# A change to a kernel

A Trainium2 kernel in Tile for eight cores. Each change is traced through the code before it is run; then its result is given, and at the end why.

## The inputs

From the reference program:

~~~python
D_MODEL = 1024
BATCH = 1
SEQ = 1024
DEPTH = 2
N_A_LAYERS = DEPTH // 2
N_B_LAYERS = DEPTH - N_A_LAYERS
RET_HEADS = 4
RET_QK_DIM = 256
RET_V_DIM = 512
RET_WIDTH = RET_HEADS * RET_V_DIM
RET_QK_WIDTH = RET_HEADS * RET_QK_DIM
RET_CHUNK = 128
ROPE_BASE = 10000.0
SB_HEADS = 8
SB_QK_DIM = 128
SB_V_DIM = 256
SB_QK_WIDTH = SB_HEADS * SB_QK_DIM
SB_WIDTH = SB_HEADS * SB_V_DIM
SB_BLOCK = 128
EPS = 1e-6
kernel_name = "yoco_retention_stickbreaking_hybrid"
_drawn_inputs = setup_float32
def setup_float32(seed: int = 0) -> dict:
    key = jax.random.key(0)
    ks = jax.random.split(key, 12)
    d = D_MODEL
    ret_in_cols = 2 * RET_QK_WIDTH + 2 * RET_WIDTH
    sb_in_cols = SB_QK_WIDTH + SB_WIDTH
    kv_cols = SB_QK_WIDTH + SB_WIDTH
    def gain(k, shape):
        return 1.0 + 0.02 * jax.random.normal(k, shape, jnp.float32)
    def dense(k, shape, fan_in):
        return jax.random.normal(k, shape, jnp.float32) * (fan_in ** -0.5)
    return {
        "x": jax.random.normal(ks[0], (BATCH, SEQ, d), jnp.float32),
        "ret_norm_pre": gain(ks[1], (N_A_LAYERS, d)),
        "ret_w_in": dense(ks[2], (N_A_LAYERS, d, ret_in_cols), d),
        "ret_w_out": dense(ks[3], (N_A_LAYERS, RET_WIDTH, d), RET_WIDTH),
        "ret_norm_post": gain(ks[4], (N_A_LAYERS, d)),
        "kv_norm": gain(ks[5], (d,)),
        "w_kv": dense(ks[6], (d, kv_cols), d),
        "sb_norm_pre": gain(ks[7], (N_B_LAYERS, d)),
        "sb_w_in": dense(ks[8], (N_B_LAYERS, d, sb_in_cols), d),
        "sb_w_out": dense(ks[9], (N_B_LAYERS, SB_WIDTH, d), SB_WIDTH),
        "sb_norm_post": gain(ks[10], (N_B_LAYERS, d)),
    }
def setup_float32(seed=0):
    import zlib
    import numpy as np
    out = dict(_drawn_inputs(seed))
    spreads = {}
    factors = {'ret_norm_post': 3.309, 'kv_norm': 4.223, 'sb_norm_pre': 4.375, 'sb_norm_post': 5.052}
    for name, (base, spread) in spreads.items():
        noise = np.random.default_rng([zlib.crc32(name.encode()), seed]).standard_normal(out[name].shape)
        drawn = base * np.exp(spread * noise) if base else spread * noise
        out[name] = __import__('jax').numpy.asarray(drawn.astype(out[name].dtype))
    for name, factor in factors.items():
        out[name] = (out[name] * factor).astype(out[name].dtype)
    return out
def setup_inputs():
    return {k: jnp.asarray(v).astype(jnp.bfloat16) for k, v in setup_float32(0).items()}
~~~

## The kernel

This version passes the check below. Parts that the changes do not touch are left out, as marked.

~~~python
import math
import numpy as np
import concourse.bass as bass
from concourse import mybir
from concourse.libnrt import (
    TRN2_NUM_CORES_PER_NODE,
    PhysicalAddress,
    get_dma_mask_from_physical,
    logical_to_physical_core_id,
)
from concourse.kernels.custom_comms.operand import DstId, remote_transfer
AF = mybir.ActivationFunctionType
ALU = mybir.AluOpType
BF = mybir.dt.bfloat16
F32 = mybir.dt.float32
F16 = mybir.dt.float16
ET = mybir.EngineType
GROUPS = [list(range(8))]
EPS = 1e-6
def _h(a):
    return np.ascontiguousarray(a).astype(np.float16)
def input_shard_spec():
    return {}
def p2p(arm, sem, moves):
    c = arm.logical % 8
    me = arm.pa.phys
    todo = []
    for n, (d, src, dst) in enumerate(moves(c)):
        to = logical_to_physical_core_id(arm.logical - c + d, arm.node_id_4, trn_type="TRN2")
        todo.append((bin(get_dma_mask_from_physical(me, to)).count("1"), n, to, src, dst))
    each = 16 // len(todo)
    if sum(t[0] < 16 for t in todo) * each > 8:
        each //= 2
    taken, out = 0, []
    for _, _, to, src, dst in sorted(todo, key=lambda t: t[:2]):
        free = get_dma_mask_from_physical(me, to) & ~taken
        mask = sum(1 << e for e in [e for e in range(16) if free >> e & 1][:each])
        taken |= mask
        pa = PhysicalAddress.from_phys(to)
        out.append(remote_transfer(dst_ids=[DstId(rid=pa.rid, pnc=pa.pnc)], dma_engine_mask=mask, remote_sem=sem, src=src, dst=dst))
    return out
def kernel(tc, ins, outs):
    nc = tc.nc
    x_d = ins["x"][0]
    w_in = ins["ret_w_in"][0].rearrange("(k p) n -> p k n", p=128)
    w_out = ins["ret_w_out"][0].rearrange("(k p) n -> p k n", p=128)
    w_kv = ins["w_kv"].rearrange("(k p) n -> p k n", p=128)
    s_in = ins["sb_w_in"][0].rearrange("(k p) n -> p k n", p=128)
    inv = (1.0 / (10000.0 ** (np.arange(128, dtype=np.float32) / 128.0))).astype(np.float32)
    eye = np.eye(128, dtype=np.float32)
    jj, ii = np.meshgrid(np.arange(128), np.arange(128), indexing="ij")
    sb_mask = np.where(ii >= jj, -60000.0, 0.0)
    pick = np.zeros((128, 240), np.float32)
    pick[np.arange(128), 112 + np.arange(128) % 16] = 1.0
    pick2 = np.zeros((128, 192), np.float32)
    pick2[np.arange(128), 64 + np.arange(128) % 64] = 1.0
    cst_d = nc.inline_tensor(_h(np.concatenate([eye, sb_mask, pick, pick2], 1)), name="c_cst")
    tab = np.zeros((8, 128, 4, 512), np.float32)
    for c in range(8):
        par, hd = c >> 1 & 1, 2 * (c >> 2) + (c & 1)
        pos = (128 * (2 * np.arange(4)[:, None] + par) + np.arange(128)[None, :]).reshape(-1)
        ang = inv[:, None] * pos[None, :].astype(np.float32)
        tab[c, :, 0] = 0.25 * np.cos(ang)
        tab[c, :, 1] = 0.25 * np.sin(ang)
        lg = np.log1p(-(2.0 ** (-5.0 - hd)))
        for n, shift in enumerate((0, 128 * (2 * par - 1))):
            dd = (256 * np.arange(4)[:, None] + shift + np.arange(128)[None, :]).reshape(1, -1) - np.arange(128)[:, None]
            tab[c, :, 2 + n] = np.where(dd >= 0, np.exp(lg * np.maximum(dd, 0)), 0.0)
    tab_d = nc.inline_tensor(_h(tab), name="c_tab")
# ... lines 70 to 72 left out
    with (
# ... lines 74 to 79 left out
        tc.psum_pool(name="tp", bufs=3) as tpp,
        tc.manual_schedule(engines={ET.PE, ET.DVE, ET.Activation, ET.Pool, ET.SP}),
    ):
        def mm_tile():
            return mmp.tile([128, 512], F32, name="mm")
        def tp_tile(dt=F16):
            return tpp.tile([128, 8, 128], dt, name="tp", tag="tp")
        cst = cp.tile([128, 688], F16, name="cst")
        nc.scalar.dma_start(out=cst[:], in_=cst_d[:, :])
        ident, smask, pick, pick2 = cst[:, 0:128], cst[:, 128:256], cst[:, 256:496], cst[:, 496:688]
        gr = [cp.tile([8 * n, 128], BF, name=f"gr{n}") for n in (1, 2)]
        nc.scalar.dma_start(out=gr[0][:], in_=ins["ret_norm_pre"][0].rearrange("(a p) -> a p", p=128))
        x_sb = bigp.tile([128, 4, 1024], BF, name="x_sb", tag="big")
        xT = bigp.tile([128, 8, 512], F16, name="xT", tag="big")
        wqk = bigp.tile([128, 2, 8, 256], BF, name="wqk", tag="big")
        for b in range(4):
            nc.sync.dma_start(out=x_sb[:, b, :], in_=x_d[bass.ds(par * 128 + 256 * b, 128), :])
            if b > 1:
                k = slice(4 * (b - 2), 4 * (b - 2) + 4)
# ... lines 99 to 101 left out
        wv = bigp.tile([128, 8, 512], BF, name="wv", tag="big")
        for k in (slice(0, 4), slice(4, 8)):
            nc.sync.dma_start(out=wv[:, k], in_=w_in[:, k, bass.ds(hd * 512 + 2048, 512)])
        tab = wp.tile([128, 4, 512], F16, name="tab")
        nc.sync.dma_start(out=tab[:], in_=tab_d[bass.ds(pid, 1)][0])
        nc.sync.dma_start(out=wqk[:, 0], in_=w_in[:, :, bass.ds(hd * 256, 256)])
        wg = bigp.tile([128, 8, 512], BF, name="wg", tag="big")
        nc.sync.dma_start(out=wg[:], in_=w_in[:, :, bass.ds(hd * 512 + 4096, 512)])
        x_own = wp.tile([128, 2, 512], BF, name="x_own")
# ... lines 111 to 113 left out
        wo = bigp.tile([128, 4, 1024], BF, name="wo", tag="big")
        nc.sync.dma_start(out=wo[:], in_=w_out[:, bass.ds(hd * 4, 4), :])
        ress = [wp.tile([128, 4, 1024], BF, name=f"res{a}") for a in range(2)]
        for a in range(2):
            nc.gpsimd.memset(ress[a][:], 0.0)
        mhalf = cp.tile([128, 8], F32, name="mhalf")
        nc.vector.memset(mhalf[:], -0.5)
        zeros = cp.tile([128, 1], F32, name="zeros")
        nc.vector.memset(zeros[:], 0.0)
        ones = cp.tile([128, 128], F16, name="ones")
        nc.vector.memset(ones[:], 1.0)
        def rsqrt(dst, mean, n=1):
            tmp = sp.tile([128, 8], F32, name="rs_tmp")
            nc.vector.tensor_scalar(tmp[:, 0:n], mean, EPS, None, op0=ALU.add)
            nc.gpsimd.tensor_tensor(dst, tmp[:, 0:n], mhalf[:, 0:n], op=ALU.pow)
        g2 = cp.tile([128, 128], F32, name="g2")
        for cc in range(2):
            nc.gpsimd.tensor_copy(g2[:, 64 * cc:64 * cc + 64], pick2[:, 64:128])
        g16 = cp.tile([128, 8, 16], F32, name="g16")
        nc.gpsimd.tensor_copy(g16[:], pick[:, 112:128].unsqueeze(1).to_broadcast([128, 8, 16]))
        def row_sums(st, n, parts=2):
            ps = tpp.tile([128, 512], F32, name="st", tag="tp")
            nc.tensor.matmul(ps[:, 0:n], lhsT=g2[:] if parts == 2 else g16[:].rearrange("p a b -> p (a b)"), rhs=st, start=True, stop=True)
            return ps[:, 0:n]
        wrm = rp.tile([128, 512], BF, name="wrm", tag="r00")
        nc.vector.memset(wrm[:], 0.0)
        wps = mm_tile()
        for _ in range(7):
            nc.tensor.matmul(wps[:], lhsT=wrm[:, 0:128], rhs=wrm[:], start=True, stop=True)
        identb = cp.tile([128, 128], BF, name="identb")
        nc.vector.tensor_copy(identb[:], ident)
        id32 = cp.tile([16, 16], F32, name="id32")
        nc.vector.tensor_copy(id32[:], cst[0:16, 0:16])
        gT = cp.tile([128, 24], F32, name="gT")
        def gain(n):
            rows, at = 8 * n + 8, 8 * n
            grh = cp.tile([rows, 128], F32, name=f"grh{n}")
            (nc.gpsimd if n else nc.vector).tensor_copy(grh[:], gr[n][:])
            gps = mm_tile()
            nc.tensor.matmul(gps[:, 0:rows], lhsT=grh[:], rhs=id32[0:rows, 0:rows], start=True, stop=True)
            nc.vector.tensor_copy(gT[:, at:at + rows], gps[:, 0:rows])
        gain(0)
        ssq = cp.tile([128, 4], F32, name="ssq")
        rx = cp.tile([128, 4], F32, name="rx")
        def x_square(b, eng):
            if eng == "act":
                junk = rp.tile([128, 1024], F16, name="junk")
                nc.scalar.activation(junk[:], x_sb[:, b, :], AF.Square, scale=1.0 / 32, accum_out=ssq[:, b:b + 1])
            else:
                t2 = rp.tile([128, 1024], F16, name="junkd", tag="t2")
                nc.vector.tensor_tensor_reduce(out=t2[:], in0=x_sb[:, b, :], in1=x_sb[:, b, :], scale=1.0 / 1024, scalar=0.0, op0=ALU.mult, op1=ALU.add, accum_out=ssq[:, b:b + 1])
        def x_transpose(b):
            s = slice(b * 128, (b + 1) * 128)
            tp = tp_tile(BF)
            for k in range(8):
                nc.tensor.transpose(tp[:, k, :], x_sb[:, b, k * 128:(k + 1) * 128], identb[:])
            nc.vector.tensor_tensor(xT[:, 0:5, s], tp[:, 0:5], gT[:, 0:5].unsqueeze(2).to_broadcast([128, 5, 128]), op=ALU.mult)
            for k in range(5, 8):
                nc.scalar.activation(xT[:, k, s], tp[:, k, :], AF.Copy, scale=gT[:, k:k + 1])
        def proj(n, ps, m, s=slice(0, 512), ks=range(8)):
            for k in ks:
                nc.tensor.matmul(ps[m][:, s], lhsT=wqk[:, n, k, m * 128:(m + 1) * 128], rhs=xT[:, k, s], start=(k == 0), stop=(k == 7))
        def rope(dst, ps):
            parts = []
            for m in range(2):
                for f in range(2):
                    a = rp.tile([128, 512], F16, name=f"r{m}{f}")
                    nc.vector.tensor_tensor(a[:], ps[m][:], csr[:, f, :], op=ALU.mult)
                    parts.append(a)
            nc.vector.tensor_tensor(dst[:, 0, :], parts[0][:], parts[3][:], op=ALU.subtract)
            nc.vector.tensor_tensor(dst[:, 1, :], parts[1][:], parts[2][:], op=ALU.add)
# ... lines 185 to 197 left out
        kT = [wp.tile([128, 2, 512], F16, name=f"kT{n}", tag=f"kT{n}") for n in range(2)]
        vS = [wp.tile([128, 4, 512], F16, name=f"vS{n}", tag=f"vS{n}") for n in range(2)]
        qT = wp.tile([128, 2, 512], F16, name="qT", tag="qT")
        def v_proj(b):
            ps = mm_tile()
            for k in range(8):
                nc.tensor.matmul(ps[:], lhsT=xT[:, k, b * 128:(b + 1) * 128], rhs=wv[:, k, :], start=(k == 0), stop=(k == 7))
            nc.scalar.activation(vS[0][:, b, :], ps[:], AF.Copy, scale=rx[:, b:b + 1])
        rsqrt(rx[:], ssq[:], 4)
        diag = wp.tile([128, 4, 128], F16, name="diag", tag="ysA")
# ... lines 208 to 212 left out
        csr = wp.tile([128, 2, 512], F32, name="csr", tag="csr")
# ... lines 214 to 218 left out
        with tc.collective(replica_groups=GROUPS, shared_outs=[kT[1][:], vS[1][:]], sems=3) as cc:
# ... lines 220 to 223 left out
            for n, t in enumerate((kT, vS)):
                cc.wait_inc(cc.sems[n], 16, acquire=[t[1][:]])
            cc.wait_inc(cc.sems[2], passed.remote_sem_inc(), acquire=[kT[1][:]])
        wkv = bigp.tile([128, 8, 512], BF, name="wkv", tag="big")
        nc.gpsimd.memset(wkv[0:1, 0, 0:1], 0.0)
# ... lines 229 to 231 left out
        wg2 = wp.tile([128, 8, 256], BF, name="wg2")
        nc.sync.dma_start(out=wg2[:], in_=s_in[:, :, bass.ds(pid * 256 + 1024, 256)])
        gpost = cp.tile([128, 512], BF, name="gpost")
        for cc in range(2):
            nc.sync.dma_start(out=gpost[64 * cc:64 * cc + 64, :], in_=ins["ret_norm_post"][0:1, cc * 512:(cc + 1) * 512].to_broadcast([64, 512]))
        wo2 = wp.tile([128, 2, 1024], BF, name="wo2")
        nc.sync.dma_start(out=wo2[:], in_=ins["sb_w_out"][0][bass.ds(pid * 256, 256), :].rearrange("(k p) n -> p k n", p=128))
        gpost2 = cp.tile([128, 512], BF, name="gpost2")
        for cc in range(2):
            nc.sync.dma_start(out=gpost2[64 * cc:64 * cc + 64, :], in_=ins["sb_norm_post"][0:1, cc * 512:(cc + 1) * 512].to_broadcast([64, 512]))
        gpost8 = cp.tile([128, 128], BF, name="gpost8")
        for u in range(8):
            nc.sync.dma_start(out=gpost8[16 * u:16 * u + 16, :], in_=ins["sb_norm_post"][0:1, u * 128:(u + 1) * 128].to_broadcast([16, 128]))
        own_sq = cp.tile([128, 2], F32, name="own_sq")
        for a in range(2):
            junk = rp.tile([128, 512], F16, name="junk5", tag="junk")
            nc.scalar.activation(junk[:], x_own[:, a], AF.Square, scale=1.0 / 32, accum_out=own_sq[:, a:a + 1])
        own_ssq = cp.tile([128, 2], F32, name="own_ssq")
        own_r = cp.tile([128, 2], F32, name="own_r")
        own_inv = cp.tile([128, 2], F32, name="own_inv")
        xu = wp.tile([128, 2, 512], F16, name="xu")
        sg = wp.tile([128, 4, 512], F16, name="sg", tag="sg")
        def gate_a(b, hook=None):
            ps = mm_tile()
            for k in range(8):
                nc.tensor.matmul(ps[:], lhsT=xT[:, k, b * 128:(b + 1) * 128], rhs=wg[:, k, :], start=(k == 0), stop=(k == 7))
                if hook and k == 4:
                    hook()
            nc.scalar.activation(sg[:, b, :], ps[:], AF.Silu, scale=rx[:, b:b + 1])
        qps = [mm_tile() for _ in range(2)]
        for m in range(2):
            proj(0, qps, m)
        rope(qT, qps)
        wkv_h = wkv[:].bitcast(F16)
        wg2_h = wg2[:].bitcast(F16)
        gate_a(0)
        gain(1)
        for k in range(8):
            nc.scalar.activation(wkv_h[:, k, 0:128], wkv[:, k, 0:128], AF.Copy, scale=gT[:, 16 + k:17 + k])
        ST = [[wp.tile([128, (4 - j) * 128], F16, name=f"ST{n}{j}") for j in range(4)] for n in range(2)]
        for j in range(4):
            for n in range(2):
                ps = mm_tile()
                W = (4 - j) * 128
                for m in range(2):
                    nc.tensor.matmul(ps[:, 0:W], lhsT=kT[n][:, m, j * 128:(j + 1) * 128], rhs=qT[:, m, j * 128:512], start=(m == 0), stop=(m == 1))
                nc.vector.tensor_tensor(ST[n][j][:], ps[:, 0:W], tab[:, 2 + n, 0:W], op=ALU.mult)
        ogs, ogTs, gn, mvs, rstd = {}, {}, {}, {}, {}
        def retain(b):
            ps = mm_tile()
            for j in range(b + 1):
                for n in range(2):
                    nc.tensor.matmul(ps[:], lhsT=ST[n][j][:, (b - j) * 128:(b - j + 1) * 128], rhs=vS[n][:, j, :], start=(j + n == 0), stop=(j == b and n == 1))
            gn[b] = ps
        def gn_stats(b):
            st = sp.tile([128, 6], F32, name="st")
            mvs[b] = sp.tile([128, 2], F32, name="mv")
            nc.vector.bn_stats(st[:], gn[b][:])
            nc.vector.bn_aggr(mvs[b][:], st[:])
        def gn_gate(b):
            mv = mvs[b]
            ogs[b] = rp.tile([128, 512], F16, name="og", tag="r01")
            nc.vector.scalar_tensor_tensor(ogs[b][:], gn[b][:], mv[:, 0:1], sg[:, b, :], op0=ALU.subtract, op1=ALU.mult)
            rstd[b] = sp.tile([128, 1], F32, name="rstd")
            rsqrt(rstd[b][:], mv[:, 1:2])
        ysn = [wp.tile([128, 2, 1024], F16, name=f"ysn{a}", tag=("ysA", "ysB")[a]) for a in range(2)]
        def og_transpose(b):
            tp = tp_tile()
            for k in range(4):
                nc.tensor.transpose(tp[:, k, :], ogs[b][:, k * 128:(k + 1) * 128], ident)
            ogTs[b] = rp.tile([128, 4, 128], F16, name="ogT", tag="r10")
            nc.scalar.copy(ogTs[b][:], tp[:, 0:4, :])
        def out_a(b, c):
            ps = mm_tile()
            for k in range(4):
                nc.tensor.matmul(ps[:], lhsT=ogTs[b][:, k, :], rhs=wo[:, k, c * 512:(c + 1) * 512], start=(k == 0), stop=(k == 3))
            o = ysn[b // 2][:, b % 2, c * 512:(c + 1) * 512]
            if c or b > 1:
                nc.scalar.activation(o, ps[:], AF.Copy, scale=rstd[b][:])
            else:
                nc.vector.tensor_scalar(o, ps[:], rstd[b][:], None, op0=ALU.mult)
        yb = bigp.tile([128, 2, 2, 1024], F16, name="yb", tag="big")
        uA = [bigp.tile([128, 8, 512], F16, name=f"uA{a}", tag="big") for a in range(2)]
        yg = wp.tile([128, 2, 512], F16, name="yg", tag="yg")
        h1 = wp.tile([128, 2, 512], F32, name="h1", tag="h1")
        uTs = [wp.tile([128, 8, 64], F16, name=f"uT{a}") for a in range(2)]
        def send_rows(cc, sem, a):
            def moves(c):
                h, pr = 2 * (c >> 2) + (c & 1), c >> 1 & 1
                at = 64 * (h & 1)
                return [(4 * u + 2 * pr + s, ysn[a][64 * s:64 * s + 64, u], yb[at:at + 64, a, h >> 1]) for u in range(2) for s in range(2)]
            for arm in tc.SwitchCoreId([ET.Pool], n=TRN2_NUM_CORES_PER_NODE):
                cc.remote_dma_fused(p2p(arm, sem.sem, moves))
        st3s, rys = {}, {}
        def h_sum(a):
            ps = mm_tile()
            for u in range(2):
                for cc in range(2):
                    nc.tensor.matmul(ps[64 * cc:64 * cc + 64, :], lhsT=pick2[:, 64:128], rhs=yb[:, a, u, cc * 512:(cc + 1) * 512], start=(u == 0), stop=(u == 1))
            st3s[a] = st3 = cp.tile([128, 3], F32, name=f"st3{a}")
            nc.vector.tensor_tensor(yg[:, a], ps[:], gpost[:], op=ALU.mult)
            junk = rp.tile([128, 512], F16, name="junk5", tag="junk")
            nc.scalar.activation(junk[:], ps[:], AF.Square, scale=1.0 / 32, accum_out=st3[:, 0:1])
            j2 = rp.tile([128, 512], F16, name="j2", tag="r11")
            nc.vector.tensor_tensor_reduce(out=j2[:], in0=yg[:, a], in1=x_own[:, a], scale=2.0 / 1024, scalar=0.0, op0=ALU.mult, op1=ALU.add, accum_out=st3[:, 1:2])
            junk = rp.tile([128, 512], F16, name="junk5", tag="junk")
            nc.scalar.activation(junk[:], yg[:, a], AF.Square, scale=1.0 / 32, accum_out=st3[:, 2:3])
        def h_norm(a, hook1=None, hook2=None):
            ps = row_sums(st3s[a][:], 3)
            rys[a] = ry = cp.tile([128, 1], F32, name=f"ry{a}")
            sm = sp.tile([128, 3], F32, name="sm")
            nc.vector.tensor_copy(sm[:], ps)
            rsqrt(ry[:], sm[:, 0:1])
            if hook1:
                hook1()
            hs = sp.tile([128, 2], F32, name="hs")
            nc.vector.tensor_scalar(hs[:, 0:1], sm[:, 2:3], ry[:], sm[:, 1:2], op0=ALU.mult, op1=ALU.add)
            nc.vector.tensor_scalar(hs[:, 1:2], hs[:, 0:1], ry[:], own_ssq[:, a:a + 1], op0=ALU.mult, op1=ALU.add)
            rh = sp.tile([128, 1], F32, name="rh")
            rsqrt(rh[:], hs[:, 1:2])
            if hook2:
                hook2()
            return rh
        def h_transpose(a, rh):
            dg = rp.tile([128, 2, 128], F16, name="dg")
            nc.vector.tensor_scalar(dg[:, 0, :], ident, rh[:], own_inv[:, a:a + 1], op0=ALU.mult, op1=ALU.mult)
            nc.vector.tensor_scalar(dg[:, 1, :], ident, rh[:], rys[a][:], op0=ALU.mult, op1=ALU.mult)
            ps = mm_tile()
            for k in range(4):
                b = slice(k * 128, (k + 1) * 128)
                nc.tensor.matmul(ps[:, b], lhsT=xu[:, a, b], rhs=dg[:, 0, :], start=True, stop=False)
                nc.tensor.matmul(ps[:, b], lhsT=yg[:, a, b], rhs=dg[:, 1, :], start=False, stop=True)
            halves = ps[:].rearrange("p (k c t) -> p c k t", k=4, c=2)
            for g in range(2):
                ev = nc.scalar.copy if g or a else nc.vector.tensor_copy
                ev(uTs[a][:, 4 * g:4 * g + 4, :], halves[:, g])
        def h_rows(a):
            nc.vector.scalar_tensor_tensor(h1[:, a], yg[:, a], rys[a][:], x_own[:, a], op0=ALU.mult, op1=ALU.add)
        def send_u(cc, sems, a):
            for g in range(2):
                inc = cc.remote_dma_broadcast_einops(uA[a][:, 4 * g:4 * g + 4].rearrange("p k (r t) -> p k r t", r=8), uTs[a][:, 4 * g:4 * g + 4], remote_sem=sems[g], repeat="R P k t -> S P k R t")
            return inc
        def wait_u(cc, sems, a, inc):
            for g in range(2):
                cc.wait_inc(sems[g], inc, acquire=[uA[a][:, 4 * g:4 * g + 4]])
        with tc.collective(replica_groups=GROUPS, shared_outs=[yb[:, 0]], sems=2) as cc:
            passed = cc.remote_sem_update_broadcast(cc.sems[1]).ins
            retain(0)
            gn_stats(0)
            gn_gate(0)
            retain(1)
            gn_stats(1)
            gate_a(1, lambda: og_transpose(0))
            gn_gate(1)
            out_a(0, 0)
            out_a(0, 1)
            og_transpose(1)
            gate_a(2, lambda: (out_a(1, 0), out_a(1, 1)))
            nc.vector.tensor_copy(own_ssq[:], row_sums(own_sq[:], 2))
            rsqrt(own_r[:], own_ssq[:], 2)
            nc.vector.tensor_scalar(own_inv[:], own_ssq[:], EPS, None, op0=ALU.add)
            nc.vector.tensor_tensor(own_inv[:], own_inv[:], own_r[:], op=ALU.mult)
            send_rows(cc, cc.sems[0], 0)
            nc.gpsimd.tensor_tensor(xu[:], x_own[:], own_r[:].unsqueeze(2).to_broadcast([128, 2, 512]), op=ALU.mult)
            cc.wait_inc(cc.sems[0], 16, acquire=[yb[:, 0]])
            cc.wait_inc(cc.sems[1], passed.remote_sem_inc(), acquire=[yb[:, 0]])
        def fold_kv(ks):
            for k in ks:
                nc.scalar.activation(wkv_h[:, k, 128:512], wkv[:, k, 128:512], AF.Copy, scale=gT[:, 8 + k:9 + k])
        fold_kv(range(4))
        retain(2)
        gn_stats(2)
        gn_gate(2)
        gate_a(3)
        h_sum(0)
        og_transpose(2)
        retain(3)
        rh = h_norm(0, lambda: gn_stats(3), lambda: gn_gate(3))
        out_a(2, 0)
        out_a(2, 1)
        og_transpose(3)
        h_transpose(0, rh)
        out_a(3, 0)
        out_a(3, 1)
        fold_kv(range(4, 8))
        h_rows(0)
        for k in range(8):
            nc.vector.tensor_scalar(wg2_h[:, k, :], wg2[:, k, :], gT[:, 16 + k:17 + k], None, op0=ALU.mult)
        warm = sp.tile([128, 1], F32, name="warm")
        nc.scalar.activation(warm[:], zeros[:], AF.Sigmoid)
        with tc.collective(replica_groups=GROUPS, shared_outs=[uA[0][:, 0:4], uA[0][:, 4:8], yb[:, 1]], sems=4) as cc:
            passed = cc.remote_sem_update_broadcast(cc.sems[3]).ins
            inc = send_u(cc, cc.sems[0:2], 0)
            send_rows(cc, cc.sems[2], 1)
# ... lines 426 to 428 left out
        q2 = wp.tile([128, 1024], F16, name="q2", tag="kT0")
        k2 = wp.tile([128, 1024], F16, name="k2", tag="kT1")
        sgT = wp.tile([128, 2, 1024], F16, name="sgT", tag="sg")
        v2 = wp.tile([128, 8, 256], F16, name="v2", tag="vS0")
        def proj_b(a, parts, hook=None):
            s = slice(a * 512, (a + 1) * 512)
            ps = {n: mm_tile() for n in parts}
            for k in range(8):
                if hook and k == 5:
                    hook()
                for n in parts:
                    w = wkv_h[:, k, n * 128:(n + 1) * 128] if n < 2 else wg2_h[:, k, (n - 2) * 128:(n - 1) * 128]
                    nc.tensor.matmul(ps[n][:], lhsT=w, rhs=uA[a][:, k, :], start=(k == 0), stop=(k == 7))
            return ps
        def qk_b(a, ps):
            s = slice(a * 512, (a + 1) * 512)
            nc.scalar.copy(q2[:, s], ps[0][:])
            nc.scalar.copy(k2[:, s], ps[1][:])
        def gate_b(a, ps):
            s = slice(a * 512, (a + 1) * 512)
            for e in range(2):
                sig = rp.tile([128, 512], F16, name="sig", tag="r10")
                nc.scalar.activation(sig[:], ps[2 + e][:], AF.Sigmoid)
                nc.vector.tensor_tensor(sgT[:, e, s], ps[2 + e][:], sig[:], op=ALU.mult)
        def v2_proj(t):
            ps = mm_tile()
            for u in range(2):
                for k in range(8):
                    nc.tensor.matmul(ps[:, u * 256:(u + 1) * 256], lhsT=uA[t // 4][:, k, (t + u) % 4 * 128:((t + u) % 4 + 1) * 128], rhs=wkv_h[:, k, 256:512], start=(k == 0), stop=(k == 7))
            nc.scalar.copy(v2[:, t:t + 2, :], ps[:].rearrange("p (u f) -> p u f", u=2))
        scl = -1.0 / math.sqrt(128.0)
        nP, wS, oS, ysrc, wTs = {}, {}, {}, {}, {}
        ybr = [bigp.tile([128, 4, 1024], F16, name=f"ybr{a}", tag="big") for a in range(2)]
        def sb_scores(i):
            W = (i + 1) * 128
            if i in (7, 6, 5, 4, 3):
                nP[i] = bigp.tile([128, 2, 1024], F32, name="nP", tag="big")[:]
            elif i == 2:
                low = bigp.tile([128, 2, 1024], F32, name="nP", tag="big")
                nP[2], nP[1], nP[0] = low[:, :, 0:384], low[:, :, 384:640], low[:, :, 640:768]
            for lo in reversed(range(0, W, 512)):
                hi = min(lo + 512, W)
                ps = mm_tile()
                nc.tensor.matmul(ps[:, 0:hi - lo], lhsT=q2[:, i * 128:(i + 1) * 128], rhs=k2[:, lo:hi], start=True, stop=(hi != W))
                if hi == W:
                    nc.tensor.matmul(ps[:, hi - lo - 128:hi - lo], lhsT=ident, rhs=smask, start=False, stop=True)
                nc.scalar.activation(nP[i][:, 0, lo:hi], ps[:, 0:hi - lo], AF.Sigmoid, scale=scl)
        def sb_weights(i, hook=None):
            W = (i + 1) * 128
            n, P = nP[i][:, 0], nP[i][:, 1]
            rev = slice(W - 1, None, -1)
            nc.vector.tensor_tensor_scan(P[:, rev], data0=n[:, rev], data1=zeros[:].to_broadcast([128, W]), initial=1.0, op0=ALU.mult, op1=ALU.add)
            if hook:
                hook()
            if i < 4:
                w = wp.tile([128, W], F16, name=f"w{i}", tag=f"ST0{3 - i}")
            else:
                w = rp.tile([128, 1024], F16, name="w", tag="w")
            wS[i] = w
            nc.vector.memset(w[:, W - 1:W], 0.0)
            nc.vector.tensor_tensor(w[:, 0:W - 1], P[:, 1:W], P[:, 0:W - 1], op=ALU.subtract)
        def sb_transpose(i):
            w = wS[i]
            tp = tp_tile()
            for j in range(i, -1, -1):
                nc.tensor.transpose(tp[:, j, :], w[:, j * 128:(j + 1) * 128], ident)
            wTs[i] = rp.tile([128, 8, 128], F16, name="wT", tag="wT")
            nc.scalar.copy(wTs[i][:, 0:i + 1, :], tp[:, 0:i + 1, :])
        def sb_out(i):
            ps = mm_tile()
            for e in range(2):
                for j in range(i + 1):
                    nc.tensor.matmul(ps[:, e * 128:(e + 1) * 128], lhsT=v2[:, j, e * 128:(e + 1) * 128], rhs=wTs[i][:, j, :], start=(j == 0), stop=(j == i))
            oS[i] = rp.tile([128, 2, 128], F16, name="ogt")
            nc.vector.tensor_tensor(oS[i][:], ps[:, 0:256].rearrange("p (e t) -> p e t", e=2), sgT[:, :, i * 128:(i + 1) * 128], op=ALU.mult)
        def sb_y(i):
            if i in (3, 1, 7, 5):
                ysrc[i // 2] = wp.tile([128, 2, 1024], F16, name="ysrc", tag=("ysA", "ysB")[i // 2 % 2])
            ys = ysrc[i // 2]
            chunks = [(0, 512), (512, 1024)] if i != 4 else [(0, 512), (512, 768), (768, 1024)]
            for n, (lo, hi) in enumerate(chunks):
                ps = mm_tile()
                for e in range(2):
                    nc.tensor.matmul(ps[:, 0:hi - lo], lhsT=oS[i][:, e, :], rhs=wo2[:, e, lo:hi], start=(e == 0), stop=(e == 1))
                ev = nc.vector.tensor_copy if n == 2 or i > 4 and n == 0 else nc.scalar.copy
                ev(ys[:, i % 2, lo:hi], ps[:, 0:hi - lo])
        hfs = wp.tile([128, 2, 512], BF, name="hfs", tag="yg")
        outv = outs[0][0].rearrange("(i q) d -> q i d", q=128)
        def send_block(i):
            if i == 4:
                for s in (slice(0, 512), slice(512, 1024)):
                    cc.remote_dma_broadcast_einops(ybr[1][:, 0, s], ysrc[2][:, 0, s], remote_sem=cc.sems[4], rearrange="R (S p) f -> S (R p) f", sizes=dict(S=8, p=16))
                return None
            return cc.remote_dma_broadcast_einops(ybr[i // 4][:, i % 4], ysrc[i // 2][:, i % 2], remote_sem=cc.sems[i], rearrange="R (S p) f -> S (R p) f", sizes=dict(S=8, p=16))
        def gather(sem, hf, blocks):
            for arm in tc.SwitchCoreId([ET.Pool], n=TRN2_NUM_CORES_PER_NODE):
                cc.remote_dma_fused(p2p(arm, sem, lambda c: [(0, hf[64 * n + 16 * (i % 4):64 * n + 16 * (i % 4) + 16], ress[i // 4][16 * c:16 * c + 16, i % 4, 512 * n:512 * n + 512]) for i in blocks for n in range(2)]))
        def announce(sems):
            for arm in tc.SwitchCoreId([ET.Pool], n=TRN2_NUM_CORES_PER_NODE):
                if arm.logical % 8:
                    me = DstId(rid=arm.pa.rid, pnc=arm.pa.pnc)
                    for sem in sems:
                        for _ in range(6):
                            cc.remote_dma_fused([remote_transfer(dst_ids=[me], dma_engine_mask=0xFFFF, remote_sem=sem.sem)])
        def sum_rows(blocks):
            for i in blocks:
                cc.wait_inc(cc.sems[i], inc, acquire=[ybr[i // 4][:, i % 4]])
            ps = tpp.tile([128, 512], F32, name="st", tag="tp")
            for n, i in enumerate(blocks):
                at = 112 - 16 * (i % 4)
                for c in range(2):
                    nc.tensor.matmul(ps[64 * c:64 * c + 64, :], lhsT=pick[:, at:at + 64], rhs=ybr[i // 4][:, i % 4, c * 512:(c + 1) * 512], start=(n == 0), stop=(n == len(blocks) - 1))
            return ps
        def finish_rows(blocks, sem, ps, hook=None):
            a, b0, nb = blocks[0] // 4, min(blocks) % 4, len(blocks)
            sq = sp.tile([128, 1], F32, name="sq")
            junk = rp.tile([128, 512], F16, name="junk5", tag="junk")
            nc.scalar.activation(junk[:], ps[:], AF.Square, scale=1.0 / 32, accum_out=sq[:])
            if hook:
                hook()
            r2 = sp.tile([128, 1], F32, name="r2")
            rsqrt(r2[:], row_sums(sq[:], 1))
            y2 = wp.tile([128, 512], F32, name="y2", tag="csr")
            nc.vector.tensor_tensor(y2[:], ps[:], gpost2[:], op=ALU.mult)
            hf = hfs[:, sem % 2]
            nc.vector.scalar_tensor_tensor(hf, y2[:], r2[:], h1s[:, a], op0=ALU.mult, op1=ALU.add)
            res = ress[a][:, b0:b0 + nb]
            gather(cc.sems[sem].sem, hf, blocks)
            cc.wait_inc(cc.sems[sem], 96, acquire=[res])
            with tc.If(pid == 0):
                nc.sync.dma_start(out=outv[:, min(blocks):min(blocks) + nb], in_=res)
        def finish_row(i, sem):
            cc.wait_inc(cc.sems[i], inc * (2 if i == 4 else 1), acquire=[ybr[i // 4][:, i % 4]])
            ps = mm_tile()
            for odd in range(2):
                for q in range(4):
                    u = 2 * q + odd
                    nc.tensor.matmul(ps[32 * q:32 * q + 32, 0:128], lhsT=pick[:, 112 - 16 * odd:144 - 16 * odd], rhs=ybr[i // 4][:, i % 4, u * 128:u * 128 + 128], start=(odd == 0), stop=(odd == 1))
            sq = sp.tile([128, 1], F32, name="sq")
            junk = rp.tile([128, 512], F16, name="junk5", tag="junk")
            nc.scalar.activation(junk[:, 0:128], ps[:, 0:128], AF.Square, scale=1.0 / 32, accum_out=sq[:])
            r2 = sp.tile([128, 1], F32, name="r2")
            rsqrt(r2[:], row_sums(sq[:], 1, 8))
            y2 = rp.tile([128, 128], F32, name="y28", tag="t2")
            nc.vector.tensor_tensor(y2[:], ps[:, 0:128], gpost8[:], op=ALU.mult)
            hf = rp.tile([128, 128], BF, name="hf8")
            nc.vector.scalar_tensor_tensor(hf[:], y2[:], r2[:], h1x[i % 2][:], op0=ALU.mult, op1=ALU.add)
            for arm in tc.SwitchCoreId([ET.Pool], n=TRN2_NUM_CORES_PER_NODE):
                cc.remote_dma_fused(p2p(arm, cc.sems[sem].sem, lambda c: [(0, hf[16 * u:16 * u + 16, :], ress[i // 4][16 * c:16 * c + 16, i % 4, 128 * u:128 * u + 128]) for u in range(8)]))
            res = ress[i // 4][:, i % 4]
            cc.wait_inc(cc.sems[sem], 96, acquire=[res])
            with tc.If(pid == 0):
                nc.sync.dma_start(out=outv[:, i], in_=res)
        qk_b(0, proj_b(0, (0, 1)))
        h_sum(1)
        v2_proj(0)
        rh = h_norm(1)
        for i in (3, 2, 1, 0):
            sb_scores(i)
        v2_proj(2)
        h_transpose(1, rh)
        ps = proj_b(0, (2, 3))
        sb_weights(3)
        sb_weights(2)
        h1s = wp.tile([128, 2, 512], F32, name="h1s", tag="vS1")
        with tc.collective(replica_groups=GROUPS, shared_outs=[uA[1][:, 0:4], uA[1][:, 4:8]], sems=2) as cc:
            wait_u(cc, cc.sems[0:2], 1, send_u(cc, cc.sems[0:2], 1))
        def send_residual(cc, sem):
            for a in range(2):
                def moves(c):
                    i = 16 * (c // 2)
                    return [(4 * (c % 2) + n, h1[at + 16 * n:at + 16 * n + 16, a], h1s[at + i:at + i + 16, a]) for n in range(4) for at in (0, 64)]
                for arm in tc.SwitchCoreId([ET.Pool], n=TRN2_NUM_CORES_PER_NODE):
                    cc.remote_dma_fused(p2p(arm, sem.sem, moves))
        outs_l = [ybr[i // 4][:, i % 4] for i in range(8)] + [ress[0][:], ress[1][:, 2:4], ress[1][:, 1:2], ress[1][:, 0:1], h1s[:]]
        with tc.collective(replica_groups=GROUPS, shared_outs=outs_l, sems=14) as cc:
# ... lines 605 to 630 left out
            sb_scores(6)
            cc.wait_inc(cc.sems[11], 24, acquire=[h1s[:]])
            cc.wait_inc(cc.sems[12], passed.remote_sem_inc(), acquire=[h1s[:]])
            h1x = [cp.tile([128, 128], F32, name=f"h1x{n}") for n in range(2)]
            for i in (5, 4):
                for u in range(8):
                    at = 64 * (u // 4) + 16 * (i % 4)
                    nc.sync.dma_start(out=h1x[i % 2][16 * u:16 * u + 16, :], in_=h1s[at:at + 16, 1, u % 4 * 128:u % 4 * 128 + 128])
            low = {}
            ps = proj_b(1, (2, 3), lambda: low.update(ps=sum_rows((3, 2, 1, 0))))
            sb_weights(6)
            finish_rows((3, 2, 1, 0), 8, low["ps"])
# ... lines 643 to 669 left out
~~~

## The check

Each version is built for the chip and then run in the instruction-level simulator with its race detector on. The run must end, and the outputs must be finite and agree with the reference within bounds. A version can fail by a data race, a semaphore race, a deadlock, NaN or inf, wrong values, a read of memory that it has not written, or a refusal by the build. The simulator fills memory that was never written with NaN and refuses most reads of bytes that still belong to an earlier tile. Tile gives a tile its slot at its first write; tiles of one tag take their slots in the order in which the code first writes them, while other ready work may be reordered; a deadlock over slots is found when the kernel is built.

## Change 1, to the kernel above

~~~diff
--- before.py
+++ after.py
@@ -49,12 +49,13 @@
     inv = (1.0 / (10000.0 ** (np.arange(128, dtype=np.float32) / 128.0))).astype(np.float32)
     eye = np.eye(128, dtype=np.float32)
     jj, ii = np.meshgrid(np.arange(128), np.arange(128), indexing="ij")
-    sb_mask = np.where(ii >= jj, -60000.0, 0.0)
+    sb_mask = np.where(ii >= jj, 1.0, 0.0)
     pick = np.zeros((128, 240), np.float32)
     pick[np.arange(128), 112 + np.arange(128) % 16] = 1.0
     pick2 = np.zeros((128, 192), np.float32)
     pick2[np.arange(128), 64 + np.arange(128) % 64] = 1.0
-    cst_d = nc.inline_tensor(_h(np.concatenate([eye, sb_mask, pick, pick2], 1)), name="c_cst")
+    pick4 = (np.arange(128)[:, None] % 32 == np.arange(32)[None, :]).astype(np.float32)
+    cst_d = nc.inline_tensor(_h(np.concatenate([eye, sb_mask, pick, pick2, pick4], 1)), name="c_cst")
     tab = np.zeros((8, 128, 4, 512), np.float32)
     for c in range(8):
         par, hd = c >> 1 & 1, 2 * (c >> 2) + (c & 1)
@@ -84,7 +85,7 @@
             return mmp.tile([128, 512], F32, name="mm")
         def tp_tile(dt=F16):
             return tpp.tile([128, 8, 128], dt, name="tp", tag="tp")
-        cst = cp.tile([128, 688], F16, name="cst")
+        cst = cp.tile([128, 720], F16, name="cst")
         nc.scalar.dma_start(out=cst[:], in_=cst_d[:, :])
         ident, smask, pick, pick2 = cst[:, 0:128], cst[:, 128:256], cst[:, 256:496], cst[:, 496:688]
         gr = [cp.tile([8 * n, 128], BF, name=f"gr{n}") for n in (1, 2)]
@@ -131,9 +132,11 @@
             nc.gpsimd.tensor_copy(g2[:, 64 * cc:64 * cc + 64], pick2[:, 64:128])
         g16 = cp.tile([128, 8, 16], F32, name="g16")
         nc.gpsimd.tensor_copy(g16[:], pick[:, 112:128].unsqueeze(1).to_broadcast([128, 8, 16]))
+        g32 = cp.tile([128, 4, 32], F32, name="g32")
+        nc.gpsimd.tensor_copy(g32[:], cst[:, 688:720].unsqueeze(1).to_broadcast([128, 4, 32]))
         def row_sums(st, n, parts=2):
             ps = tpp.tile([128, 512], F32, name="st", tag="tp")
-            nc.tensor.matmul(ps[:, 0:n], lhsT=g2[:] if parts == 2 else g16[:].rearrange("p a b -> p (a b)"), rhs=st, start=True, stop=True)
+            nc.tensor.matmul(ps[:, 0:n], lhsT=g2[:] if parts == 2 else (g32 if parts == 4 else g16)[:].rearrange("p a b -> p (a b)"), rhs=st, start=True, stop=True)
             return ps[:, 0:n]
         wrm = rp.tile([128, 512], BF, name="wrm", tag="r00")
         nc.vector.memset(wrm[:], 0.0)
@@ -265,21 +268,24 @@
         wkv_h = wkv[:].bitcast(F16)
         wg2_h = wg2[:].bitcast(F16)
         gate_a(0)
+        ST = [[wp.tile([128, (4 - j) * 128], F16, name=f"ST{n}{j}") for j in range(4)] for n in range(2)]
+        def scores(j, lo, hi):
+            for n in range(2):
+                ps = mm_tile()
+                for m in range(2):
+                    nc.tensor.matmul(ps[:, lo:hi], lhsT=kT[n][:, m, j * 128:(j + 1) * 128], rhs=qT[:, m, j * 128 + lo:j * 128 + hi], start=(m == 0), stop=(m == 1))
+                nc.vector.tensor_tensor(ST[n][j][:, lo:hi], ps[:, lo:hi], tab[:, 2 + n, lo:hi], op=ALU.mult)
+        scores(0, 0, 256)
+        scores(1, 0, 128)
         gain(1)
         for k in range(8):
             nc.scalar.activation(wkv_h[:, k, 0:128], wkv[:, k, 0:128], AF.Copy, scale=gT[:, 16 + k:17 + k])
-        ST = [[wp.tile([128, (4 - j) * 128], F16, name=f"ST{n}{j}") for j in range(4)] for n in range(2)]
-        for j in range(4):
-            for n in range(2):
-                ps = mm_tile()
-                W = (4 - j) * 128
-                for m in range(2):
-                    nc.tensor.matmul(ps[:, 0:W], lhsT=kT[n][:, m, j * 128:(j + 1) * 128], rhs=qT[:, m, j * 128:512], start=(m == 0), stop=(m == 1))
-                nc.vector.tensor_tensor(ST[n][j][:], ps[:, 0:W], tab[:, 2 + n, 0:W], op=ALU.mult)
         ogs, ogTs, gn, mvs, rstd = {}, {}, {}, {}, {}
-        def retain(b):
+        def retain(b, hook=None):
             ps = mm_tile()
             for j in range(b + 1):
+                if hook and j == 1:
+                    hook()
                 for n in range(2):
                     nc.tensor.matmul(ps[:], lhsT=ST[n][j][:, (b - j) * 128:(b - j + 1) * 128], rhs=vS[n][:, j, :], start=(j + n == 0), stop=(j == b and n == 1))
             gn[b] = ps
@@ -336,26 +342,25 @@
             nc.vector.tensor_tensor_reduce(out=j2[:], in0=yg[:, a], in1=x_own[:, a], scale=2.0 / 1024, scalar=0.0, op0=ALU.mult, op1=ALU.add, accum_out=st3[:, 1:2])
             junk = rp.tile([128, 512], F16, name="junk5", tag="junk")
             nc.scalar.activation(junk[:], yg[:, a], AF.Square, scale=1.0 / 32, accum_out=st3[:, 2:3])
-        def h_norm(a, hook1=None, hook2=None):
-            ps = row_sums(st3s[a][:], 3)
+        def h_norm(a, ps, hook=None):
             rys[a] = ry = cp.tile([128, 1], F32, name=f"ry{a}")
             sm = sp.tile([128, 3], F32, name="sm")
             nc.vector.tensor_copy(sm[:], ps)
             rsqrt(ry[:], sm[:, 0:1])
-            if hook1:
-                hook1()
             hs = sp.tile([128, 2], F32, name="hs")
             nc.vector.tensor_scalar(hs[:, 0:1], sm[:, 2:3], ry[:], sm[:, 1:2], op0=ALU.mult, op1=ALU.add)
             nc.vector.tensor_scalar(hs[:, 1:2], hs[:, 0:1], ry[:], own_ssq[:, a:a + 1], op0=ALU.mult, op1=ALU.add)
             rh = sp.tile([128, 1], F32, name="rh")
             rsqrt(rh[:], hs[:, 1:2])
-            if hook2:
-                hook2()
+            if hook:
+                hook()
             return rh
-        def h_transpose(a, rh):
+        def h_transpose(a, rh, hook=None):
             dg = rp.tile([128, 2, 128], F16, name="dg")
             nc.vector.tensor_scalar(dg[:, 0, :], ident, rh[:], own_inv[:, a:a + 1], op0=ALU.mult, op1=ALU.mult)
             nc.vector.tensor_scalar(dg[:, 1, :], ident, rh[:], rys[a][:], op0=ALU.mult, op1=ALU.mult)
+            if hook:
+                hook()
             ps = mm_tile()
             for k in range(4):
                 b = slice(k * 128, (k + 1) * 128)
@@ -386,7 +391,10 @@
             out_a(0, 0)
             out_a(0, 1)
             og_transpose(1)
-            gate_a(2, lambda: (out_a(1, 0), out_a(1, 1)))
+            scores(0, 256, 512)
+            scores(1, 128, 384)
+            out_a(1, 0)
+            out_a(1, 1)
             nc.vector.tensor_copy(own_ssq[:], row_sums(own_sq[:], 2))
             rsqrt(own_r[:], own_ssq[:], 2)
             nc.vector.tensor_scalar(own_inv[:], own_ssq[:], EPS, None, op0=ALU.add)
@@ -398,25 +406,32 @@
         def fold_kv(ks):
             for k in ks:
                 nc.scalar.activation(wkv_h[:, k, 128:512], wkv[:, k, 128:512], AF.Copy, scale=gT[:, 8 + k:9 + k])
+        gate_a(2)
+        scores(2, 0, 256)
+        scores(3, 0, 128)
         fold_kv(range(4))
         retain(2)
         gn_stats(2)
         gn_gate(2)
+        h_sum(0)
         gate_a(3)
-        h_sum(0)
         og_transpose(2)
-        retain(3)
-        rh = h_norm(0, lambda: gn_stats(3), lambda: gn_gate(3))
+        early = {}
+        retain(3, lambda: early.update(ps=row_sums(st3s[0][:], 3)))
+        rh = h_norm(0, early["ps"], lambda: gn_stats(3))
         out_a(2, 0)
         out_a(2, 1)
+        h_transpose(0, rh, lambda: gn_gate(3))
         og_transpose(3)
-        h_transpose(0, rh)
         out_a(3, 0)
         out_a(3, 1)
         fold_kv(range(4, 8))
         h_rows(0)
         for k in range(8):
             nc.vector.tensor_scalar(wg2_h[:, k, :], wg2[:, k, :], gT[:, 16 + k:17 + k], None, op0=ALU.mult)
+        kept = wp.tile([128, 1024], F16, name="kept", tag="qT")
+        nc.vector.memset(kept[:, 0:896], 0.0)
+        nc.vector.tensor_copy(kept[:, 896:1024], smask)
         warm = sp.tile([128, 1], F32, name="warm")
         nc.scalar.activation(warm[:], zeros[:], AF.Sigmoid)
         with tc.collective(replica_groups=GROUPS, shared_outs=[uA[0][:, 0:4], uA[0][:, 4:8], yb[:, 1]], sems=4) as cc:
@@ -450,9 +465,11 @@
                 sig = rp.tile([128, 512], F16, name="sig", tag="r10")
                 nc.scalar.activation(sig[:], ps[2 + e][:], AF.Sigmoid)
                 nc.vector.tensor_tensor(sgT[:, e, s], ps[2 + e][:], sig[:], op=ALU.mult)
-        def v2_proj(t):
+        def v2_proj(t, hook=None):
             ps = mm_tile()
             for u in range(2):
+                if hook and u:
+                    hook()
                 for k in range(8):
                     nc.tensor.matmul(ps[:, u * 256:(u + 1) * 256], lhsT=uA[t // 4][:, k, (t + u) % 4 * 128:((t + u) % 4 + 1) * 128], rhs=wkv_h[:, k, 256:512], start=(k == 0), stop=(k == 7))
             nc.scalar.copy(v2[:, t:t + 2, :], ps[:].rearrange("p (u f) -> p u f", u=2))
@@ -469,15 +486,13 @@
             for lo in reversed(range(0, W, 512)):
                 hi = min(lo + 512, W)
                 ps = mm_tile()
-                nc.tensor.matmul(ps[:, 0:hi - lo], lhsT=q2[:, i * 128:(i + 1) * 128], rhs=k2[:, lo:hi], start=True, stop=(hi != W))
-                if hi == W:
-                    nc.tensor.matmul(ps[:, hi - lo - 128:hi - lo], lhsT=ident, rhs=smask, start=False, stop=True)
+                nc.tensor.matmul(ps[:, 0:hi - lo], lhsT=q2[:, i * 128:(i + 1) * 128], rhs=k2[:, lo:hi], start=True, stop=True)
                 nc.scalar.activation(nP[i][:, 0, lo:hi], ps[:, 0:hi - lo], AF.Sigmoid, scale=scl)
         def sb_weights(i, hook=None):
             W = (i + 1) * 128
             n, P = nP[i][:, 0], nP[i][:, 1]
             rev = slice(W - 1, None, -1)
-            nc.vector.tensor_tensor_scan(P[:, rev], data0=n[:, rev], data1=zeros[:].to_broadcast([128, W]), initial=1.0, op0=ALU.mult, op1=ALU.add)
+            nc.vector.tensor_tensor_scan(P[:, rev], data0=n[:, rev], data1=kept[:, 1023:1023 - W:-1] if W < 1024 else kept[:, ::-1], initial=1.0, op0=ALU.mult, op1=ALU.max)
             if hook:
                 hook()
             if i < 4:
@@ -520,9 +535,6 @@
                     cc.remote_dma_broadcast_einops(ybr[1][:, 0, s], ysrc[2][:, 0, s], remote_sem=cc.sems[4], rearrange="R (S p) f -> S (R p) f", sizes=dict(S=8, p=16))
                 return None
             return cc.remote_dma_broadcast_einops(ybr[i // 4][:, i % 4], ysrc[i // 2][:, i % 2], remote_sem=cc.sems[i], rearrange="R (S p) f -> S (R p) f", sizes=dict(S=8, p=16))
-        def gather(sem, hf, blocks):
-            for arm in tc.SwitchCoreId([ET.Pool], n=TRN2_NUM_CORES_PER_NODE):
-                cc.remote_dma_fused(p2p(arm, sem, lambda c: [(0, hf[64 * n + 16 * (i % 4):64 * n + 16 * (i % 4) + 16], ress[i // 4][16 * c:16 * c + 16, i % 4, 512 * n:512 * n + 512]) for i in blocks for n in range(2)]))
         def announce(sems):
             for arm in tc.SwitchCoreId([ET.Pool], n=TRN2_NUM_CORES_PER_NODE):
                 if arm.logical % 8:
@@ -534,26 +546,31 @@
             for i in blocks:
                 cc.wait_inc(cc.sems[i], inc, acquire=[ybr[i // 4][:, i % 4]])
             ps = tpp.tile([128, 512], F32, name="st", tag="tp")
-            for n, i in enumerate(blocks):
-                at = 112 - 16 * (i % 4)
-                for c in range(2):
-                    nc.tensor.matmul(ps[64 * c:64 * c + 64, :], lhsT=pick[:, at:at + 64], rhs=ybr[i // 4][:, i % 4, c * 512:(c + 1) * 512], start=(n == 0), stop=(n == len(blocks) - 1))
+            nb = len(blocks)
+            w = 128 * nb
+            for odd in range(2):
+                for c in range(8 // nb):
+                    for i in [i for i in blocks if i % 2 == odd]:
+                        at = 64 * c + 32 * (i // 2) if nb == 4 else 32 * c
+                        nc.tensor.matmul(ps[at:at + 32, 0:w], lhsT=pick[:, 112 - 16 * odd:144 - 16 * odd], rhs=ybr[i // 4][:, i % 4, c * w:(c + 1) * w], start=(odd == 0), stop=(odd == 1))
             return ps
         def finish_rows(blocks, sem, ps, hook=None):
             a, b0, nb = blocks[0] // 4, min(blocks) % 4, len(blocks)
+            w = 128 * nb
             sq = sp.tile([128, 1], F32, name="sq")
             junk = rp.tile([128, 512], F16, name="junk5", tag="junk")
-            nc.scalar.activation(junk[:], ps[:], AF.Square, scale=1.0 / 32, accum_out=sq[:])
+            nc.scalar.activation(junk[:, 0:w], ps[:, 0:w], AF.Square, scale=1.0 / 32, accum_out=sq[:])
             if hook:
                 hook()
             r2 = sp.tile([128, 1], F32, name="r2")
-            rsqrt(r2[:], row_sums(sq[:], 1))
+            rsqrt(r2[:], row_sums(sq[:], 1, 8 // nb))
             y2 = wp.tile([128, 512], F32, name="y2", tag="csr")
-            nc.vector.tensor_tensor(y2[:], ps[:], gpost2[:], op=ALU.mult)
-            hf = hfs[:, sem % 2]
-            nc.vector.scalar_tensor_tensor(hf, y2[:], r2[:], h1s[:, a], op0=ALU.mult, op1=ALU.add)
+            nc.vector.tensor_tensor(y2[:, 0:w], ps[:, 0:w], gpost2[:] if nb == 4 else gpost4[:], op=ALU.mult)
+            hf = hfs[:, sem % 2, 0:w]
+            nc.vector.scalar_tensor_tensor(hf, y2[:, 0:w], r2[:], h1s[:, a] if nb == 4 else h1q[:], op0=ALU.mult, op1=ALU.add)
             res = ress[a][:, b0:b0 + nb]
-            gather(cc.sems[sem].sem, hf, blocks)
+            for arm in tc.SwitchCoreId([ET.Pool], n=TRN2_NUM_CORES_PER_NODE):
+                cc.remote_dma_fused(p2p(arm, cc.sems[sem].sem, lambda c: [(0, hf[16 * nb * n + 16 * (i % nb):16 * nb * n + 16 * (i % nb) + 16], ress[a][16 * c:16 * c + 16, i % 4, w * n:w * n + w]) for i in blocks for n in range(8 // nb)]))
             cc.wait_inc(cc.sems[sem], 96, acquire=[res])
             with tc.If(pid == 0):
                 nc.sync.dma_start(out=outv[:, min(blocks):min(blocks) + nb], in_=res)
@@ -580,9 +597,8 @@
             with tc.If(pid == 0):
                 nc.sync.dma_start(out=outv[:, i], in_=res)
         qk_b(0, proj_b(0, (0, 1)))
-        h_sum(1)
-        v2_proj(0)
-        rh = h_norm(1)
+        v2_proj(0, lambda: h_sum(1))
+        rh = h_norm(1, row_sums(st3s[1][:], 3))
         for i in (3, 2, 1, 0):
             sb_scores(i)
         v2_proj(2)
@@ -590,6 +606,9 @@
         ps = proj_b(0, (2, 3))
         sb_weights(3)
         sb_weights(2)
+        gpost4 = wp.tile([128, 256], BF, name="gpost4", tag="ST11")
+        for q in range(4):
+            nc.sync.dma_start(out=gpost4[32 * q:32 * q + 32, :], in_=ins["sb_norm_post"][0:1, q * 256:(q + 1) * 256].to_broadcast([32, 256]))
         h1s = wp.tile([128, 2, 512], F32, name="h1s", tag="vS1")
         with tc.collective(replica_groups=GROUPS, shared_outs=[uA[1][:, 0:4], uA[1][:, 4:8]], sems=2) as cc:
             wait_u(cc, cc.sems[0:2], 1, send_u(cc, cc.sems[0:2], 1))
@@ -632,6 +651,10 @@
             cc.wait_inc(cc.sems[11], 24, acquire=[h1s[:]])
             cc.wait_inc(cc.sems[12], passed.remote_sem_inc(), acquire=[h1s[:]])
             h1x = [cp.tile([128, 128], F32, name=f"h1x{n}") for n in range(2)]
+            h1q = wp.tile([128, 256], F32, name="h1q", tag="ST10")
+            for q in range(4):
+                at = 64 * (q // 2) + 32
+                nc.sync.dma_start(out=h1q[32 * q:32 * q + 32, :], in_=h1s[at:at + 32, 1, q % 2 * 256:q % 2 * 256 + 256])
             for i in (5, 4):
                 for u in range(8):
                     at = 64 * (u // 4) + 16 * (i % 4)
~~~

### Trace

1. Hunks in order.
- `sb_mask` becomes 1.0/0.0, and `pick4` (128x32) joins `cst_d`.
- `cst` grows to 720 columns.
- `g32` [128,4,32] F32 is added; `row_sums` gains `parts == 4`.
- The score loop becomes `scores(j, lo, hi)`, issued in pieces; `retain` gains a hook.
- `h_norm` takes `ps` and one hook; `h_transpose` gains a hook.
- `gate_a(2)` leaves the first collective, and scores enter it.
- `h_sum(0)` moves ahead of `gate_a(3)`, `row_sums` into `retain(3)`, `gn_gate(3)` into `h_transpose`.
- `kept` takes tag `qT`.
- `v2_proj` gains a hook.
- `sb_scores` drops the mask matmul; the scan uses `kept` with `max`.
- `gather` is removed; `sum_rows` and `finish_rows` get a new layout.
- `h_sum(1)` moves inside `v2_proj(0)`.
- `gpost4` (tag `ST11`) and `h1q` (tag `ST10`) are added.

2. Constants. The widths are 128+128+240+192+32 = 720, which matches `cst`. `cst[:, 688:720]` is therefore `pick4`, with a one where p%32 == b. `g32` flattened to 128 columns has m = 32a+b, so its matmul sums rows of equal p%32. Pool reads SBUF only here, which is legal.

3. Do the score pieces cover every ST column before it is read? j=0 gets 0:256 and 256:512. j=1 (width 384) gets 0:128 and 128:384. j=2 gets 0:256 and j=3 gets 0:128. The largest qT index is j=1: 128+384 = 512, in range. `retain(0)` reads ST[n][0] 0:128. `retain(1)` reads j=0 128:256 and j=1 0:128, both issued before `gain(1)`. `retain(2)` reads j=0 256:384, j=1 128:256, j=2 0:128; the last comes from `scores(2, 0, 256)` just above it. `retain(3)` reads 384:512, 256:384, 128:256, 0:128. All are written. `tab[:, 2 + n, lo:hi]` keeps the old column alignment.

4. Can the new order block an engine? In the first collective, `send_rows(..., 0)` needs ysn[0], hence out_a(0) and out_a(1). These need sg[0], sg[1] and the first two gn_gates, not gate_a(2). The scores read kT[1], whose Pool wait is earlier. So the Pool wait on `cc.sems[0]` does not depend on work queued after it. `gate_a(2)` precedes `gn_gate(2)`, which reads sg[:,2].

5. The later stretch. On PE: retain(2), h_sum(0), gate_a(3), og_transpose(2), retain(3) with `row_sums` at j=1, out_a(2), h_transpose(0), og_transpose(3). `row_sums` waits for st3 from DVE and ACT. Does either need something behind it on PE? DVE's part needs h_sum's bank and x_own; ACT's squares need ps and yg. No. The row_sums tile has tag `tp` in a 3-slot pool, and the neighbouring tp tile is emptied by the ACT copy in og_transpose(2). Its matmul lies in another bank, so retain(3)'s open group keeps its bits.

6. DVE next: sm copy, hs, `gn_stats(3)`, dg, `gn_gate(3)`. gn_gate(3) needs sg[:,3], the Silu on ACT ahead of out_a(2). rh needs Pool's pow, queued in the same order. og_transpose(3) then reads ogs[3], already issued. In code order rstd[3] is now first written after out_a(2) has used rstd[2]. No cycle appears. The mm slot count is in omitted lines, but tiles held across calls are only gn[b] and the current one or two.

7. `v2_proj(0, lambda: h_sum(1))`: u=0 finishes columns 0:256 before the hook. h_sum takes its own mm tile, and u=1 starts later in columns 256:512. The PSUM page of the Trainium skill says a starting matmul clears bits and not data, so the finished half stays. `row_sums(st3s[1][:], 3)` is evaluated after h_sum(1) set st3s[1].

8. The mask. `jj` is the row (query) and `ii` the column (key), so `smask` is 1 for key >= query. `kept` is zero in 0:896 and smask in 896:1024, both written before any scan. For W=128, `1023:895:-1` gives 128 elements. For W=512, `1023:511:-1` gives 512. For W=1024 the slice `::-1` avoids a stop of -1. In reverse, the diagonal block comes first, aligned with `n[:, rev]`.

9. Is the recurrence the same? Masked: max(n*1, 1) = 1 because n is a sigmoid, at most 1. Previously -60000 times the negative scl gave a sigmoid of 1, so P was also 1. Unmasked: max(n*state, 0) = n*state, since both are nonnegative. The differences are thus unchanged and `w[:, W-1]` stays 0. Operands are SBUF F32 and F16, all starting at partition 0; VectorE computes in fp32, per its skill page, so mixed dtypes convert on read. The two inputs share a quadrant, avoiding that page's hang. `start=True, stop=True` closes the now single matmul.

10. `kept` reuses tag `qT`: 1024 F16 = 2048 bytes, equal to qT's 2x512 F16. qT's last reader is scores(3), issued well before the memset. Whether omitted lines use that tag later is not visible.

11. `sum_rows`, nb=4, w=512. For i=2, c=1: at = 64+32 = 96; even lhsT is pick 112:144, so ones land on rows 0..15, giving 96..111 = 64+16*2. For i=3: columns 96:128 put ones on rows 16..31, giving 112..127. Each quadrant sees a start (even), then a stop (odd). The four open groups lie in different quadrants, independent by the PSUM page. The old row order 64c+16i is reproduced.

12. nb=2, blocks taken as (7,6) from `ress[1][:, 2:4]` (the call itself is omitted): w=256, c=0..3, at=32c. Block 6 lands on 32c+0..15 and block 7 on 32c+16..31. All 128 rows, columns 0:256, are written, and the Square and multiply read exactly these. `row_sums(sq, 1, 4)` picks g32, summing p%32 over four quarters: the whole 1024 features. nb=4 gives parts 2, g2, as before.

13. `gpost4` row 32q holds features 256q on. `h1q` takes h1s rows 64*(q//2)+32 .. +63, i.e. i%4 = 2 and 3, and columns (q%2)*256. For q=3: rows 96..127, columns 256:512, features 768:1024. This matches the sum's layout. The copy follows `cc.wait_inc(cc.sems[11], 24, ...)` and sems[12]. `h1q` is 1024 bytes against ST10's 1024; `gpost4` 512 against ST11's 768. The ST readers ended with retain(3).

14. Does the 96 still hold when (7,6) goes from 4 moves to 8? With 4 moves, each=4; with 8, each=2. At 16 common engines both use 16 in all. Below 16: 4*4 > 8 halves to 2, total 8; 8*2 > 8 halves to 1, total 8. The total is equal, and (3,2,1,0) already had 8 moves. Destination slices at n=3: 768:1024, disjoint. hf rows 32n+16*(i%2) match step 12.

15. Space grows by about 64 bytes of cst and 512 of g32 per partition; the total cannot be formed. The last `gather` user shown was finish_rows, and the printed h_norm calls fit the new signature.

16. Weighing: no fault is found. The riskiest access is the reversed `kept` read, closed by the memset and copy before the second collective. What remains is omitted use of tags qT, ST10 and ST11, and space. The forecast is a pass.

Verdict before the run: it passes the check (chance of passing: 84 in 100).

### Result

The version passed the check.

## Why change 1 passed

A near version read memory that it had not written, or went out of bounds:

~~~text
concourse.bass_interp.WorkerFailure: Worker process crashed during simulation: 2 (exit code 1), 4 (exit code 1), 5 (exit code 1), 6 (exit code 1), 7 (exit code 1), 8 (exit code 1)
Worker 2 raised RuntimeError: Attempt to read data for psum tensor st_4919 (id: 112) accessed memory that's potentially conflicting with
- tp_215 (line 86, id: 7)
- tp_4793 (line 86, id: 99)
~~~

From that version to this one (the hunks that bear on the fault; 6 others are left out):

~~~diff
--- before.py
+++ after.py
@@ -547,25 +547,29 @@
                 cc.wait_inc(cc.sems[i], inc, acquire=[ybr[i // 4][:, i % 4]])
             ps = tpp.tile([128, 512], F32, name="st", tag="tp")
+            nb = len(blocks)
+            w = 128 * nb
             for odd in range(2):
-                for c in range(2):
+                for c in range(8 // nb):
                     for i in [i for i in blocks if i % 2 == odd]:
-                        at = 64 * c + 32 * (i % 4 // 2)
-                        nc.tensor.matmul(ps[at:at + 32, :], lhsT=pick[:, 112 - 16 * odd:144 - 16 * odd], rhs=ybr[i // 4][:, i % 4, c * 512:(c + 1) * 512], start=(odd == 0), stop=(odd == 1))
+                        at = 64 * c + 32 * (i // 2) if nb == 4 else 32 * c
+                        nc.tensor.matmul(ps[at:at + 32, 0:w], lhsT=pick[:, 112 - 16 * odd:144 - 16 * odd], rhs=ybr[i // 4][:, i % 4, c * w:(c + 1) * w], start=(odd == 0), stop=(odd == 1))
             return ps
         def finish_rows(blocks, sem, ps, hook=None):
             a, b0, nb = blocks[0] // 4, min(blocks) % 4, len(blocks)
+            w = 128 * nb
             sq = sp.tile([128, 1], F32, name="sq")
             junk = rp.tile([128, 512], F16, name="junk5", tag="junk")
-            nc.scalar.activation(junk[:], ps[:], AF.Square, scale=1.0 / 32, accum_out=sq[:])
+            nc.scalar.activation(junk[:, 0:w], ps[:, 0:w], AF.Square, scale=1.0 / 32, accum_out=sq[:])
             if hook:
                 hook()
             r2 = sp.tile([128, 1], F32, name="r2")
-            rsqrt(r2[:], row_sums(sq[:], 1))
+            rsqrt(r2[:], row_sums(sq[:], 1, 8 // nb))
             y2 = wp.tile([128, 512], F32, name="y2", tag="csr")
-            nc.vector.tensor_tensor(y2[:], ps[:], gpost2[:], op=ALU.mult)
-            hf = hfs[:, sem % 2]
-            nc.vector.scalar_tensor_tensor(hf, y2[:], r2[:], h1s[:, a], op0=ALU.mult, op1=ALU.add)
+            nc.vector.tensor_tensor(y2[:, 0:w], ps[:, 0:w], gpost2[:] if nb == 4 else gpost4[:], op=ALU.mult)
+            hf = hfs[:, sem % 2, 0:w]
+            nc.vector.scalar_tensor_tensor(hf, y2[:, 0:w], r2[:], h1s[:, a] if nb == 4 else h1q[:], op0=ALU.mult, op1=ALU.add)
             res = ress[a][:, b0:b0 + nb]
-            gather(cc.sems[sem].sem, hf, blocks)
+            for arm in tc.SwitchCoreId([ET.Pool], n=TRN2_NUM_CORES_PER_NODE):
+                cc.remote_dma_fused(p2p(arm, cc.sems[sem].sem, lambda c: [(0, hf[16 * nb * n + 16 * (i % nb):16 * nb * n + 16 * (i % nb) + 16], ress[a][16 * c:16 * c + 16, i % 4, w * n:w * n + w]) for i in blocks for n in range(8 // nb)]))
             cc.wait_inc(cc.sems[sem], 96, acquire=[res])
             with tc.If(pid == 0):
~~~

The place most easily broken is row coverage of the `st` tile when `sum_rows` gets two blocks. `finish_rows` reads it on all 128 partitions, in `nc.scalar.activation(junk[:, 0:w], ps[:, 0:w], ...)` and in the `gpost4` product.

For (7, 6), w = 256. `at = 64 * c + 32 * (i // 2) if nb == 4 else 32 * c` with c = 0..3 starts 32-row matmuls at 0, 32, 64 and 96, so every row of columns 0:256 is written. With four blocks, the starts are again 0, 32, 64, 96, at w = 512.

The near version used `at = 64 * c + 32 * (i % 4 // 2)` with c = 0, 1. Blocks 6 and 7 both give 1, so only rows 32..63 and 96..127 were written, while Square read `ps[:]`. Rows 0..31 and 64..95 still held earlier tiles of tag `tp`. The message names exactly that: a read of `st_4919` conflicting with `tp_215` and `tp_4793`. Only a two-block call fits: `row_sums` and the printed four-block call write every row that is read. That call is left out; the shared output `ress[1][:, 2:4]` points to the pair (7, 6). Square read the tile first, since the product is queued on DVE behind the `rsqrt` that needs Square's `sq`; both took `ps[:]`.

The first kernel was safe because its 64-column `pick` slice wrote zeros to the other rows. The rule, that most reads of bytes still owned by an earlier tile are refused, comes from the simulator check.

On a chip. No chip run of this version is shown, and a pass in the simulator leaves that open.

The trace in hindsight. The forecast was right. Steps 11 and 12 decided it: all 128 rows and exactly the read columns are written for both block counts.

Step 4 is false in "the Pool wait on `cc.sems[0]`" and "whose Pool wait is earlier": without `block_collective=True`, `cc.wait_inc` itself executes nothing, and later accesses of the acquired buffers wait. The ordering conclusion stands.

Step 16 is false in "before the second collective": `kept` is written before the third printed one, after those for `kT[1]`/`vS[1]` and `yb[:, 0]`. Steps 1 and 4 likewise call the second printed collective the first.

Step 6 guesses at mm slots, step 12 at the omitted call, and steps 10 and 15 leave unseen tag uses and space open. The pass settles slots, tags and space for the build and simulator; the arguments of the omitted call stay unseen.

To carry over. When full-width selector matmuls are narrowed to 32-row ones in a shared PSUM slot, list the output rows for every block count and compare them with the rows and columns that the next reader takes.
